# A change to a kernel

A Trainium2 kernel in raw Bass. Each change is traced through the code before it is run; then its result is given, and at the end why.

## The inputs

From the reference program:

~~~python
D_MODEL = 1024
BATCH = 1
SEQ = 256
DEPTH = 2
HEAD_DIM = 64
N_HEADS_A = 4
N_HEADS_B = 4
N_HEADS_C = 4
N_HEADS_D = 4
N_KV_D = 2
DIFF_DIM = HEAD_DIM // 2
IDX_HEADS = 8
IDX_DIM = 64
TOPK_MAX = 256
WINDOW = 128
BLOCK = 128
D_FF = 4 * D_MODEL
D_PLE = 256
ROPE_THETA = 10000.0
EPS = 1e-6
NEG_INF = -1e30
MIX_WIDTH = (N_HEADS_A + N_HEADS_B + N_HEADS_C + N_HEADS_D) * HEAD_DIM
SPLIT_WIDTHS = (
    N_HEADS_A * HEAD_DIM, N_HEADS_A * HEAD_DIM, N_HEADS_A * HEAD_DIM,
    IDX_HEADS * IDX_DIM, IDX_DIM, IDX_HEADS,
    N_HEADS_B * HEAD_DIM, N_HEADS_B * HEAD_DIM, N_HEADS_B * HEAD_DIM,
    N_HEADS_B,
    N_HEADS_C * HEAD_DIM, N_HEADS_C * HEAD_DIM, N_HEADS_C * HEAD_DIM,
    N_HEADS_D * HEAD_DIM, N_KV_D * HEAD_DIM, N_KV_D * HEAD_DIM,
)
D_IN = sum(SPLIT_WIDTHS)
D_MIX = D_MODEL
A_DIM = D_MIX // 4
A_GROUPS = 4
A_CHUNK = 128
B_HEAD_DIM = 128
B_DIM = D_MIX // 2
B_HEADS = B_DIM // B_HEAD_DIM
B_CONV = 4
B_CHUNK = 64
C_HEAD_DIM = 64
C_QBLOCK = 128
def setup_inputs(seed=0):
    out = dict(first_inputs(seed))
    for name, value in second_inputs(seed + 1).items():
        if name != "x":
            out[name + "_2"] = value
    return out
def setup_inputs(seed=0):
    import zlib
    import numpy as np
    out = dict(_drawn_inputs(seed))
    spreads = {}
    factors = {'lambda_q2': 3.304,
     'a_ln_g_2': 25.028,
     'a_ln_b_2': 28.665,
     'a_bs_2': 7.547,
     'b_norm_g_2': 14.982}
    for name, (base, spread) in spreads.items():
        noise = np.random.default_rng([zlib.crc32(name.encode()), seed]).standard_normal(out[name].shape)
        drawn = base * np.exp(spread * noise) if base else spread * noise
        out[name] = __import__('jax').numpy.asarray(drawn.astype(out[name].dtype))
    for name, factor in factors.items():
        out[name] = (out[name] * factor).astype(out[name].dtype)
    return out
~~~

## The kernel

This version passes the check below. Parts that the changes do not touch are left out, as marked.

~~~python
import math
from contextlib import ExitStack
import numpy as np
import concourse.bass as bass
from concourse import mybir
F32 = mybir.dt.float32
F32R = mybir.dt.float32r
I32 = mybir.dt.int32
U32 = mybir.dt.uint32
ALU = mybir.AluOpType
ACT = mybir.ActivationFunctionType
AX_X = mybir.AxisListType.X
P = 128
D = 1024
S = 256
NTB = S // P
KT = D // P
DEPTH = 2
# ... lines 19 to 36 left out
FT2 = FF2 // P
CH2 = 256
NCH2 = FF2 // CH2
NE = 8
N_TAPS = DEPTH * 4 * 12
ALPHA = (2.0 * DEPTH) ** 0.25
# ... lines 43 to 46 left out
HALF = FF2 // 2
# ... lines 48 to 50 left out
CT_N = 2 * NE + 2
PIECES = [(0, 512), (512, 512), (1024, HALF - 1024)]
DVE_AHEAD = 3
# ... lines 54 to 74 left out
    for tb in range(NTB):
# ... lines 76 to 104 left out
        self.sem, self.made, self.seen = sem, 0, {}
# ... lines 106 to 108 left out
def build(nc, at, n_const, const_d, w, out_d):
    ctx = ExitStack()
    def sb(name, shape, dt=F32):
        return ctx.enter_context(nc.sbuf_tensor(name, shape, dt))
    def sig(name):
        return Signal(ctx.enter_context(nc.semaphore(name)))
    def parts_at(name, base, o, shape):
        return nc.alloc_sbuf_tensor_at(name, shape, F32R, offset=base + 4 * o)
    def padded_to(n):
        at_ = (nc.sbuf_base + 31) // 32 * 32
        if at_ % n:
            sb(f"gap_at_{at_}", [P, -at_ % n // 4])
# ... lines 121 to 124 left out
    ring = sb("ring", [P, R, SLOT])
    ring_lo = parts_at("ring_lo", ring_base, 0, [P, R, SLOT])
    ring_hi = sb("ring_hi", [P, H, SLOT], F32R)
    xTh_base = padded_to(LINE)
    xT = sb("xT", [P, 2, KT, S], F32R)
    xTl_base = xTh_base + 4 * KT * S
    xTh, xTl = xT[:, 0], xT[:, 1]
    X = sb("X", [P, NTB, D])
    XN = sb("XN", [P, NTB, D])
    VEC = sb("VEC", [P, 2, D])
    ARENA_N = 17472
    arena_base = padded_to(LINE)
    ARENA = sb("ARENA", [P, ARENA_N])
    AT_ = sb("AT_", [P, 8, P])
    RW = sb("RW", [P, KT, NE])
    RWS = sb("RWS", [P, KT, 2 * NE], F32R)
    RWh, RWl = RWS[:, :, 0:NE], RWS[:, :, NE:]
    C = sb("C", [P, n_const])
    COLS = sb("COLS", [P, N_TAPS + 8])
    SM = sb("SM", [P, 900])
    POS = sb("POS", [P, NTB], I32)
    IDX = sb("IDX", [P, NTB, 8], U32)
# ... lines 147 to 153 stand in the diff
    def c(name):
        o, n = at[name]
        return C[:, o:o + n]
    ident = c("ident")
    small_at = [0]
    def small(n):
        o = small_at[0]
        small_at[0] += n
        assert small_at[0] <= 900
        return SM[:, o:o + n]
    p_bf, p_sink = small(8), small(8)
    p_lam = small(256).rearrange("p (v l d) -> p v l d", v=4, l=2)
    p_sub = small(128).rearrange("p (l d) -> p l d", l=2)
    p_alog, p_dt = small(8), small(8)
    p_bn = small(256).rearrange("p (l d) -> p l d", l=2)
    ssq, ms, rstd = small(2), small(2), small(2)
    posf = small(2)
    nmx = small(8).rearrange("p (b m) -> p b m", b=2)
    rsum = small(8).rearrange("p (b m) -> p b m", b=2)
    esk = small(8).rearrange("p (b m) -> p b m", b=2)
    rinv = small(8).rearrange("p (b m) -> p b m", b=2)
    warm = small(DEPTH)
    nsink = small(4)
    lamt = small(4)
    top8 = small(8)
    gc16, kds8, eg8, bek8 = small(16), small(8), small(8), small(8)
    EGL = small(16).rearrange("p (t h c) -> p t h c", t=2, h=4)
    iws, cums = small(16).rearrange("p (t h) -> p t h", t=2), small(8).rearrange("p (t h) -> p t h", t=2)
    ea4 = small(4)
# ... lines 183 to 188 stand in the diff
    PROJ = ar(0, NTB * D_IN).rearrange("p (t n) -> p t n", t=NTB)
    o = NTB * D_IN
    QKT = ar(o, 21 * S).rearrange("p (b s) -> p b s", b=21)
# ... lines 192 to 212 left out
    LF = sb("LF", [P, NTB, 4])
    GL = sb("GL", [P, NTB, 4])
    BETA = sb("BETA", [P, NTB, 4])
    ROT = sb("ROT", [P, 384])
# ... lines 217 to 225 left out
    JUNK = ar(o - 3584, NTB * D).rearrange("p (t n) -> p t n", t=NTB)
# ... lines 227 to 232 left out
    PLR = ar(0, NTB * D).rearrange("p (t n) -> p t n", t=NTB)
# ... lines 234 to 265 left out
    ALN = sb("ALN", [P, 2, 2, 256])
    hT2h = parts_at("hT2h", arena_base, 0, [P, FT2, S])
    hT2l = parts_at("hT2l", arena_base, FT2 * S, [P, FT2, S])
    HS = ar(2 * FT2 * S, 2 * NTB * CH2).rearrange("p (b t n) -> p b t n", b=2, t=NTB)
    HB2 = ar(2 * FT2 * S + 1024, 2 * NTB * CH2).rearrange("p (b t n) -> p b t n", b=2, t=NTB)
# ... lines 271 to 276 left out
    HST = ar(2 * FT2 * S, 1024).rearrange("p (b m s) -> p b m s", b=2, m=2)
    HBT2 = ar(2 * FT2 * S + 1024, 1024).rearrange("p (b m s) -> p b m s", b=2, m=2)
    hEh = parts_at("hEh", arena_base, 0, [P, FT2, P])
    hEl = parts_at("hEl", arena_base, FT2 * P, [P, FT2, P])
    om = 2 * FT2 * P
    PmR = parts_at("Pm", arena_base, om, [P, NTB, P])
    Pm = PmR[:, :, :].bitcast(F32)
    XG = AT_[:, :, :].rearrange("p k n -> p (k n)")
    PmT = parts_at("PmT", arena_base, om + 256, [P, NTB, P])
# ... lines 286 to 291 stand in the diff
    xgTl = parts_at("xgTl", arena_base, 2 * FT2 * S + 2 * HALF, [P, KT, P])
    e_raw = nc.alloc_sbuf_tensor_at("e_raw", [P, KT, HALF], F32, offset=ring_base)
    e_lo = parts_at("e_lo", ring_base, 0, [P, KT, HALF])
    e_hi = parts_at("e_hi", ring_base, KT * HALF, [P, KT, HALF])
    RK = ar(om + 4608, NTB * CT_N).rearrange("p (t e) -> p t e", t=NTB)
    CW = ar(om + 4608 + 64, NTB * CT_N).rearrange("p (t e) -> p t e", t=NTB)
    LG = ar(om + 4608 + 192, NTB * NE).rearrange("p (t e) -> p t e", t=NTB)
    SELECTED = ar(om + 4608 + 208, 2 * NTB * NE).rearrange("p (w t e) -> p w t e", w=2, t=NTB)
    SEL, OH = SELECTED[:, 0], SELECTED[:, 1]
    TOPV = ar(om + 4608 + 240, NTB * 8).rearrange("p (t e) -> p t e", t=NTB)
    IDXF = ar(om + 4608 + 256, NTB * 8).rearrange("p (t e) -> p t e", t=NTB)
    PR = ar(om + 4608 + 272, NTB * 4).rearrange("p (t e) -> p t e", t=NTB)
# ... lines 304 to 309 stand in the diff
    c_loaded = [sig("first_tables_loaded"), sig("tables_loaded")]
    pos_loaded = sig("positions_loaded")
# ... lines 312 to 333 left out
    dstep, astep, pstep = sig("dve_step"), sig("act_step"), sig("pool_step")
# ... lines 335 to 361 left out
    m_silu, m_hb = sig("e_silu"), sig("e_hidden")
    m_tf, m_th, m_tt = sig("e_t_full"), sig("e_t_high"), sig("e_t_taken")
# ... lines 364 to 371 stand in the diff
    r_g, r_h, r_l = sig("first_gather_half"), sig("first_tokens_high"), sig("first_tokens_low")
    n_use = {"pe": 0, "dve": 0, "act": 0}
# ... lines 374 to 376 left out
    def step(eng, ins, s):
        ins.then_inc(s.sem, 1)
        s.made += 1
        eng.wait_ge(s.sem, s.made)
# ... lines 381 to 435 left out
    def _(sp):
# ... lines 437 to 458 left out
        sp.dma_start(X[:, 0, :], w["x"][0, 0:P, :]).then_inc(x_loaded[0].sem, 16)
        for n, use in enumerate(TILES):
            if n == LEAD:
                sp.dma_start(X[:, 1, :], w["x"][0, P:S, :]).then_inc(x_loaded[1].sem, 16)
# ... lines 463 to 478 left out
        def expert(i, e):
            ds = bass.ds(e, 1)
# ... lines 481 to 497 left out
        for q, (tb, cs) in enumerate([(0, slice(0, D)), (1, slice(0, D // 2)), (1, slice(D // 2, D))]):
# ... lines 499 to 502 left out
    def maps(kind, j=0):
# ... lines 504 to 512 left out
    UNITS = [(kind, j, tb) for tb in range(NTB) for kind, j in (("c", 0), ("c", 1), ("d", 0), ("b", 0), ("a", 0))]
# ... lines 514 to 550 left out
    def _(pe):
# ... lines 552 to 612 left out
        def cols_tile(slots, j, tb, width, bank, groups=range(4), product=product, dst=G):
# ... lines 614 to 619 left out
        def rows_tile(slots, m, ah, al, k0, n, tb, out, groups=range(4), product=product):
# ... lines 621 to 630 left out
        def lead(src, ready, part, banks_of, slots_per_half, tail, after_first=None, ahead=1):
# ... lines 632 to 676 left out
        def first_cols(src, ready, widths, by, times=1, by2=None, ahead=1):
# ... lines 678 to 681 left out
        def chunk_cols(width, banks, by, dst=G):
# ... lines 683 to 755 left out
        def product_tokens(src, ready, by, tail, after_first=None):
# ... lines 757 to 763 left out
        for l in range(DEPTH):
# ... lines 765 to 855 left out
            def masks(u):
                kind, j, tb = UNITS[u]
# ... lines 858 to 867 left out
            def logits(u):
                kind, j, tb = UNITS[u]
# ... lines 870 to 893 left out
            def values(u, taken=None):
                kind, j, tb = UNITS[u]
# ... lines 896 to 1078 left out
        for l in range(DEPTH):
# ... lines 1080 to 1089 left out
            for q, i in enumerate(SEQ2):
                n0, n1 = IN2_CHUNKS[i]
                b = 2 * (q % 2)
                if 1 <= i <= 3:
                    banks_free([b, b + 1])
                    out = G[:, b:b + 2, :].rearrange("p b (m s) -> p (b m) s", m=2)
                    for j in range(2):
                        sh, sl = weights()
                        wh, wl = slot_cols_of(ring_hi, sh, 512), slot_cols_of(ring_lo, sl, 512)
                        for m in range(4):
                            ms_ = slice(m * P, (m + 1) * P)
                            for k in range(4):
                                first = j == 0 and k == 0
# ... lines 1103 to 1327 left out
        token_transposes(X, 1, x_half)
# ... lines 1329 to 1344 left out
        def gather_half(bank, half):
            g4 = G[:, bank, :].rearrange("p (k j) -> p k j", k=4)
            for k in range(4):
                cs = slice((4 * half + k) * P, (4 * half + k + 1) * P)
                for tb in range(NTB):
                    last = pe.matmul(g4[:, k, :], X[:, tb, cs], Pm[:, tb, :], start=(tb == 0), stop=(tb == 1))
# ... lines 1351 to 1355 left out
            last.then_inc(m_g.sem, 1)
        def token_of_slot(bank):
# ... lines 1358 to 1369 stand in the diff
        gather_half(4, 1).then_inc(m_g.sem, 1)
        assert n_use["pe"] == U0
        def expert_pe(i, first=False):
# ... lines 1373 to 1385 left out
            def down_e(hf, c0, c1):
                hi8, lo8 = (a[:, :, :].rearrange("p u n -> p (u n)") for a in (e_hi, e_lo))
                for c_ in range(c0, c1):
                    k, h, o_ = c_ // 2, c_ % 2, 512 * c_
                    if c_ == 0 or (o_ + 511) // HALF > (o_ - 1) // HALF:
                        pe.wait_ge(w_lo.sem, i * UNITS_E + (U0 + (4 + hf) * KT + (o_ + 511) // HALF + 1))
                    kk = hf * JT + k
                    last = product(Sp[:, h, :], hEh[:, kk, :], hEl[:, kk, :], hi8[:, o_:o_ + 512], lo8[:, o_:o_ + 512],
                                   kk == 0, kk == FT2 - 1)
                    if (o_ + 512) // HALF > o_ // HALF:
                        last.then_inc(w_used.sem, 1)
            if first:
# ... lines 1398 to 1400 left out
            for j in range(4 * KT):
                if first and j == 4:
                    pe.wait_ge(m_gd.sem, 1)
                if j == 2 * KT:
                    pe.wait_ge(m_silu.sem, i * 2 + 1)
# ... lines 1406 to 1422 stand in the diff
                    hidden_e(0)
            pe.wait_ge(m_t.sem, i + 1)
# ... lines 1425 to 1432 left out
        with pe.Fori(1, NE) as i:
# ... lines 1434 to 1436 left out
        with pe.If(over > 0):
            with pe.Fori(NE, 2 * NE) as i:
                expert_pe(i)
        n_all = pe.value_load(FLAG[0:1, 1:2], min_val=NE, max_val=2 * NE)
        pe.wait_ge(m_gd.sem, n_all + 1)
        for h in range(2):
            pe.wait_ge(z_l.sem, h + 1)
            cs = slice(h * 512, (h + 1) * 512)
            for tb in range(NTB):
                pe.matmul(G[:, 2 * tb + h, :], PmT[:, tb, :], YBh[:, cs], start=True, stop=False)
                pe.matmul(G[:, 2 * tb + h, :], PmT[:, tb, :], YBl[:, cs], start=False, stop=True).then_inc(z_s.sem, 1)
    @block.scalar
    def _(act):
# ... lines 1450 to 1452 left out
        def high_parts(upto):
            while n_hi[0] < min(upto, U0):
# ... lines 1455 to 1461 left out
                nc.scalar.activation(ring_hi[:, n % H, 0:m], ring[:, n % R, 0:m], ACT.Copy).then_inc(w_hi.sem, 1)
# ... lines 1463 to 1471 left out
        def evac(dst, scale=1.0):
            t1()
            n = dst.free_size()
            nc.scalar.activation(dst, T[1][:, 0:n].rearrange("p (k s) -> p k s", k=dst.shape[1]), ACT.Copy, scale=scale).then_inc(t_taken[1].sem, 1)
        def high_evac(i, dst, bank=None):
            n_x[i] += 1
            act.wait_ge(x_full[i].sem, n_x[i])
            nc.scalar.activation(dst, (T[i] if bank is None else bank)[:, :].rearrange("p (k s) -> p k s", k=dst.shape[1]), ACT.Copy).then_inc(x_hi[i].sem, 1)
# ... lines 1480 to 1487 left out
        def mean_square(src, tb):
            nc.scalar.activation(XN[:, tb, :], src, ACT.Square, scale=D ** -0.5, accum_out=ssq[:, tb:tb + 1]).then_inc(s_ssq.sem, 1)
# ... lines 1490 to 1494 left out
        def mean_square_of_product(tb, src=G):
# ... lines 1496 to 1511 left out
        def heads_evac(dst, bank=T[0], scale=1.0):
            act.wait_ge(p_full.sem, p_full.next("act"))
            n = dst.free_size()
            nc.scalar.activation(dst, bank[:, 0:n].rearrange("p (k s) -> p k s", k=dst.shape[1]), ACT.Copy, scale=scale).then_inc(p_taken.sem, 1)
        def exps(u):
            kind, j, tb = UNITS[u]
# ... lines 1518 to 1525 left out
        def scaled_evac(tb, halves=range(2)):
            for i in halves:
                n_x[i] += 1
                act.wait_ge(x_scaled[i].sem, n_x[i])
                nc.scalar.activation(xTh[:, 4 * i:4 * i + 4, tb * P:(tb + 1) * P], scaled_of(tb, i), ACT.Copy).then_inc(x_hi[i].sem, 1)
        def first_square(tb):
            act.wait_ge(x_loaded[tb].sem, 16)
            nc.scalar.activation(JUNK[:, tb, :], X[:, tb, :], ACT.Square, scale=D ** -0.5, accum_out=ssq[:, tb:tb + 1]).then_inc(s_ssq.sem, 1)
        for l in range(DEPTH):
# ... lines 1535 to 1642 left out
            def hidden_side(ch):
                for m in range(2):
# ... lines 1645 to 1649 left out
                    nc.scalar.activation(HBT[:, ch % 2, 2 * m:2 * m + 2, :], src, ACT.Copy).then_inc(h_side.sem, 1)
            def hidden_high(ch):
                for m in range(2):
                    act.wait_ge(h_made.sem, 2 * (N_HT * l + ch - 2) + m + 1)
                    nc.scalar.activation(hTh[:, 4 * ch + 2 * m:4 * ch + 2 * m + 2, :], HBT[:, ch % 2, 2 * m:2 * m + 2, :], ACT.Copy).then_inc(h_hi.sem, 1)
# ... lines 1655 to 1679 left out
            nc.scalar.activation(PLR[:, 0, :], Sp[:, :, :].rearrange("p b n -> p (b n)"), ACT.Copy).then_inc(a2pe.sem, 1)
            met(1, 3)
            act.wait_ge(w_used.sem, n_use["act"])
            nc.scalar.activation(PLR[:, 1, :], Sp[:, :, :].rearrange("p b n -> p (b n)"), ACT.Copy).then_inc(a2d.sem, 1)
# ... lines 1684 to 1699 left out
        for l in range(DEPTH):
# ... lines 1701 to 1728 left out
            for q, i in enumerate(SEQ2):
# ... lines 1730 to 1744 left out
                elif i <= 3:
                    nc.scalar.activation(PAD[:, 4 * (i - 1) + 2:4 * i, 3:], G[:, b + 1, :].rearrange("p (m s) -> p m s", m=2), ACT.Copy).then_inc(g_act.sem, 1)
                else:
                    o_ = BA2 + (n0 - 2560)
                    nc.scalar.activation(P2[:, 1, o_:o_ + n1 - n0], G[:, b + 1, 0:n1 - n0], ACT.Copy).then_inc(g_act.sem, 1)
# ... lines 1750 to 1784 left out
            nc.scalar.activation(WTs[:, :, :, :], Sp[:, :, :].rearrange("p c (i t) -> p c i t", i=8), ACT.Copy).then_inc(a2pe.sem, 1)
# ... lines 1786 to 1802 left out
            if l == 0:
# ... lines 1804 to 1806 left out
                def low_products(ch):
                    for m in range(2):
# ... lines 1809 to 1812 left out
                        nc.scalar.activation(HBT[:, ch % 2, 2 * m:2 * m + 2, :], ffn_banks(ch, m)[:, :, S:2 * S], ACT.Copy).then_inc(f_side.sem, 1)
                for ch in range(NCH2 + 1):
# ... lines 1815 to 1829 left out
                    if ch > 2:
                        act.wait_ge(f_made.sem, ch - 2)
                        nc.scalar.activation(hT2h[:, 2 * ch - 2:2 * ch, :], HBT2[:, (ch - 1) % 2], ACT.Copy).then_inc(f_hi.sem, 1)
                met(FT2 // 2, 1)
# ... lines 1834 to 1836 left out
        def first_tokens(half):
# ... lines 1838 to 1841 left out
            nc.scalar.activation(xgTh[:, 4 * half:4 * half + 4, :], G[:, 3 + half, :].rearrange("p (k j) -> p k j", k=4), ACT.Copy).then_inc(r_h.sem, 1)
        def gather_act(i):
            act.wait_ge(m_g.sem, i + 1)
# ... lines 1845 to 1851 stand in the diff
                act.wait_ge(e_slot[u].sem, i * (16 * UNITS_E // KT) + 16 * (j // KT + 1))
                act.wait_ge(w_used.sem, i * UNITS_E + (U0 + j - KT + 1))
                nc.scalar.activation(e_hi[:, u, :], e_raw[:, u, :], ACT.Copy).then_inc(w_hi.sem, 1)
            def gates(hf):
                act.wait_ge(w_used.sem, i * UNITS_E + (U0 + (2 * hf + 1) * KT))
                nc.scalar.activation(HSe, G[:, 0:3, :].rearrange("p b n -> p (b n)")[:, 0:HALF], ACT.Silu).then_inc(m_silu.sem, 1)
            def hidden_e(hf):
                act.wait_ge(m_tf.sem, i * 2 + (hf + 1))
                src = G[:, 3:6, :].rearrange("p b (q t) -> p (b q) t", q=4)[:, 0:JT, :]
# ... lines 1861 to 1867 stand in the diff
                    first_tokens(j - 3)
                if first and j == KT - 1:
                    act.wait_ge(d2a.sem, d2a.next("act"))
                    nc.scalar.activation(PR[:, :, 0:1], PR[:, :, 0:1], ACT.Exp).then_inc(a2d.sem, 1)
# ... lines 1872 to 1883 left out
        with act.Fori(1, NE) as i:
            expert_act(i)
        act.wait_ge(m_flag.sem, 1)
        over = act.value_load(FLAG[0:1, 0:1], min_val=0, max_val=1)
        with act.If(over > 0):
# ... lines 1889 to 1894 stand in the diff
        for tb in range(NTB):
            act.wait_ge(f_sum.sem, 2 * tb + 2)
            nc.scalar.activation(ar(2 * FT2 * S + tb * HALF, D), ACC[:, tb, :], ACT.Identity, scale=-1.0 / D, accum_out=mv[:, tb, 0:1]).then_inc(f_mean.sem, 1)
            act.wait_ge(f_mean.sem, tb + 1)
            nc.scalar.activation(ar(2 * FT2 * S + tb * HALF, D), ACC[:, tb, :], ACT.Square, bias=mv[:, tb, 0:1], accum_out=mv[:, tb, 1:2]).then_inc(f_sq.sem, 1)
    TWO_PI = 2 * math.pi
    PI_A = float(np.float32(6.28125))
    PI_B = float(np.float32(TWO_PI - PI_A))
    PI_C = float(np.float32(TWO_PI - PI_A - np.float64(np.float32(TWO_PI - PI_A))))
# ... lines 1904 to 1906 left out
    def _(dve):
# ... lines 1908 to 1910 left out
        def do(ins, s=None):
            step(dve, ins, s or dstep)
        def low_parts(upto):
            while n_lo[0] < min(upto, U0):
# ... lines 1915 to 1918 left out
                v.tensor_tensor(ring_lo[:, n % R, cs], ring[:, n % R, cs], ring_hi[:, n % H, cs].bitcast(F32), ALU.subtract).then_inc(w_lo.sem, 1)
        def low_half(half):
# ... lines 1921 to 1924 left out
            last = v.tensor_tensor(ring_lo[:, n % R, cs], ring[:, n % R, cs], ring_hi[:, n % H, cs].bitcast(F32), ALU.subtract)
# ... lines 1926 to 1934 left out
        def low_evac(i, dst, high, bank=None):
            n_x[i] += 1
            dve.wait_ge(x_hi[i].sem, n_x[i])
            v.tensor_tensor(dst, (T[i] if bank is None else bank)[:, :].rearrange("p (k s) -> p k s", k=dst.shape[1]), high.bitcast(F32), ALU.subtract).then_inc(x_taken[i].sem, 1)
# ... lines 1939 to 1969 left out
        def g_tokens(tb, src=G):
            return src[:, 2 * tb:2 * tb + 2, :].rearrange("p b n -> p (b n)")
        def normed_product(tb, gain, src=G):
# ... lines 1973 to 2002 left out
        def gained(tb):
            for i in range(2):
                dve.wait_ge(x_full[i].sem, n_x[i] + 1)
                v.tensor_tensor(scaled_of(tb, i), T[i][:, :].rearrange("p (k s) -> p k s", k=4),
                                GAIN_T[:, 4 * i:4 * i + 4].unsqueeze(2).to_broadcast([P, 4, P]), ALU.mult).then_inc(x_scaled[i].sem, 1)
            for i in range(2):
# ... lines 2009 to 2011 left out
                v.tensor_tensor(xTl[:, ks, toks], scaled_of(tb, i), xTh[:, ks, toks].bitcast(F32), ALU.subtract).then_inc(x_taken[i].sem, 1)
# ... lines 2013 to 2047 left out
        for l in range(DEPTH):
# ... lines 2049 to 2112 left out
            def maxima(u):
                kind, j, tb = UNITS[u]
# ... lines 2115 to 2120 left out
            def weigh(u):
                kind, j, tb = UNITS[u]
# ... lines 2123 to 2128 left out
            def out(u):
                kind, j, tb = UNITS[u]
# ... lines 2131 to 2201 left out
            def hidden_low(ch):
                for m in range(2):
                    dve.wait_ge(h_hi.sem, 2 * (N_HT * l + ch - 2) + m + 1)
                    ks = slice(4 * ch + 2 * m, 4 * ch + 2 * m + 2)
                    v.tensor_tensor(hTl[:, ks, :], HBT[:, ch % 2, 2 * m:2 * m + 2, :], hTh[:, ks, :].bitcast(F32), ALU.subtract).then_inc(h_lo.sem, 1)
# ... lines 2207 to 2263 left out
        def post_norm(f_of, ready, dst, s, gains_no, s_out=d2p, s_back=p2d, between=None, quarter=False):
# ... lines 2265 to 2296 left out
        for l in range(DEPTH):
# ... lines 2298 to 2423 left out
            for lv in range(1, LEVELS):
# ... lines 2425 to 2436 left out
                if 2 <= lv <= NTB + 1:
# ... lines 2438 to 2442 left out
                    do(v.tensor_tensor(KD[:, cs, :], src, kds8[:, cs].unsqueeze(2).to_broadcast([P, 4, P]), ALU.mult), t_taken[0])
                    if lv == 2:
                        rotation_ended(1)
                if 3 <= lv <= NTB + 2:
# ... lines 2447 to 2450 left out
                    do(v.tensor_tensor(z, z, p_bn[:, l, :].unsqueeze(1).to_broadcast([P, 4, P]), ALU.mult))
# ... lines 2452 to 2462 left out
            def less_state(n):
# ... lines 2464 to 2466 left out
                for hs in PAIRS if n < 3 else (slice(0, 4),):
                    cs = slice(4 * tb + hs.start, 4 * tb + hs.stop)
                    do(v.tensor_tensor(DT[rows, cs, :], VB[rows, cs, :], G[rows, 0, :].rearrange("p (h e) -> p h e", h=4)[:, hs], ALU.subtract), d2pe)
            def next_state(n):
                tb, half = n // 2, n % 2
                behind = STATE[(n + 1) % 2]
                do(v.tensor_tensor(behind, STATE[n % 2], EGL[:, tb, :, half].unsqueeze(2).to_broadcast([P, 4, P]), ALU.mult))
# ... lines 2474 to 2487 left out
            scaled_heads(0)
            less_state(3)
# ... lines 2490 to 2498 stand in the diff
            scaled_heads(1)
            met(0, 3)
# ... lines 2501 to 2503 left out
            if l == 0:
                post_norm(g_tokens, block_sum, X, d2pe, 2 * DEPTH + 2 * l + 1)
            else:
                post_norm(g_tokens, block_sum, X, d2pe, 2 * DEPTH + 2 * l + 1, r_ms, r_root, route_tables, True)
            vec_free.append(d2pe.made)
            if l == 0:
                block_evac(1)
                met(0, LEAD)
                for ch in range(NCH2 + 1):
# ... lines 2513 to 2533 left out
                    if ch > 2:
                        dve.wait_ge(f_hi.sem, ch - 2)
                        v.tensor_tensor(hT2l[:, ks, :], HBT2[:, (ch - 1) % 2], hT2h[:, ks, :].bitcast(F32), ALU.subtract).then_inc(f_lo.sem, 1)
                met(FT2 // 2, 0)
                post_norm(lambda tb: g_tokens(tb, G if tb else Sp), block_sum, X, d2pe, 2 * DEPTH + 2 * l + 2)
                vec_free.append(d2pe.made)
                met(0)
        def route(tb):
            dve.wait_ge(pe2d.sem, pe2d.next("dve"))
            do(v.tensor_reduce(LG[:, tb, :], ROUTE[:, tb, :, :].rearrange("p w e -> p e w"), AX_X, ALU.add))
# ... lines 2544 to 2548 left out
        do(v.tensor_copy(IDXF, IDX[:, :, :]))
        do(v.tensor_tensor(SELECTED, c("iota")[:, 0:NE].unsqueeze(1).unsqueeze(1).to_broadcast([P, 2, NTB, NE]),
                           IDXF[:, :, 0:2].rearrange("p t w -> p w t").unsqueeze(3).to_broadcast([P, 2, NTB, NE]), ALU.is_equal))
        do(v.tensor_tensor(ANY, SEL, OH, ALU.add), d2pe)
        do(v.tensor_scalar(LG, ANY, -1e6, 1e6, ALU.mult, ALU.add))
        do(v.tensor_tensor(PR[:, :, 0:1], TOPV[:, :, 1:2], TOPV[:, :, 0:1], ALU.subtract), d2a)
        dve.wait_ge(pe2d.sem, pe2d.next("dve"))
        do(v.tensor_tensor(RK[:, :, 0:8], LG, COUNTS.rearrange("p (t e) -> p t e", t=2), ALU.add))
        def slots(i):
            for tb in range(NTB):
                last = v.tensor_scalar(PmR[:, tb, :], c("iota"), RK[:, tb, bass.ds(i, 1)], None, ALU.is_equal)
# ... lines 2560 to 2570 stand in the diff
            do(v.tensor_reduce(CNT[:, 0:1], TOTALS, AX_X, ALU.max))
            do(v.tensor_scalar(CNT[:, 1:2], CNT[:, 0:1], float(P), None, ALU.is_gt))
            do(v.tensor_scalar(CNT[:, 2:3], CNT[:, 1:2], float(NE), float(NE), ALU.mult, ALU.add))
            do(v.tensor_copy(FLAG[:, :], CNT[:, 1:3]), m_flag)
            do(v.tensor_scalar(RK[:, :, 8:16], RK[:, :, 0:8], float(P), None, ALU.subtract))
        def token_weights():
            dve.wait_ge(a2d.sem, a2d.next("dve"))
            do(v.tensor_scalar(PR[:, :, 1:2], PR[:, :, 0:1], 1.0, None, ALU.add))
            do(v.reciprocal(PR[:, :, 2:3], PR[:, :, 1:2]))
            do(v.tensor_tensor(PR[:, :, 3:4], PR[:, :, 0:1], PR[:, :, 2:3], ALU.mult))
            for tb in range(NTB):
                do(v.tensor_scalar(CW[:, tb, 1:9], SEL[:, tb, :], PR[:, tb, 2:3], None, ALU.mult))
                do(v.scalar_tensor_tensor(CW[:, tb, 1:9], OH[:, tb, :], PR[:, tb, 3:4], CW[:, tb, 1:9], ALU.mult, ALU.add))
            do(v.tensor_copy(CW[:, :, 9:17], CW[:, :, 1:9]))
        def first_tokens(half):
            dve.wait_ge(r_h.sem, half + 1)
# ... lines 2587 to 2594 stand in the diff
        def tokens_of_slots(i):
            v.tensor_tensor(SLOTS[:, 0:2], Sp[:, 0, 0:1].to_broadcast([P, 2]), c("less"), ALU.add).then_inc(m_u.sem, 1)
            dve.wait_ge(m_u.sem, i + 1)
            v.tensor_scalar(ROWS[:, :], SLOTS[:, 0:1], 0.0, None, ALU.max).then_inc(m_t.sem, 1)
        def expert_dve(i, first=False):
            def low_part(j):
                u = j % KT
                dve.wait_ge(w_hi.sem, i * UNITS_E + (U0 + j + 1))
                v.tensor_tensor(e_lo[:, u, :], e_raw[:, u, :], e_hi[:, u, :].bitcast(F32), ALU.subtract).then_inc(w_lo.sem, 1)
            def gated_e(hf):
                dve.wait_ge(m_silu.sem, i * 2 + (hf + 1))
                dve.wait_ge(w_used.sem, i * UNITS_E + (U0 + (2 * hf + 2) * KT))
                up = G[:, 3:6, :].rearrange("p b n -> p (b n)")[:, 0:HALF]
                v.tensor_tensor(HBe.rearrange("p j q -> p q j"), HSe.rearrange("p (q j) -> p q j", j=JT), up.rearrange("p (q j) -> p q j", j=JT),
                                ALU.mult).then_inc(m_hb.sem, 1)
            def hidden_e(hf):
                dve.wait_ge(m_th.sem, i * 2 + (hf + 1))
                src = G[:, 3:6, :].rearrange("p b (q t) -> p (b q) t", q=4)[:, 0:JT, :]
# ... lines 2613 to 2621 stand in the diff
                if first and j == 2:
                    overflow()
# ... lines 2624 to 2641 stand in the diff
                if j == 2 * KT + 1 + DVE_AHEAD:
                    hidden_e(0)
                if j == 4 * KT - 1 + DVE_AHEAD:
                    gated_e(1)
                if j == 4 * KT + 2 + DVE_AHEAD:
                    hidden_e(1)
                if j == 5 * KT + 2 + DVE_AHEAD:
# ... lines 2649 to 2651 left out
        with dve.Fori(1, NE) as i:
            expert_dve(i)
        over = dve.value_load(FLAG[0:1, 0:1], min_val=0, max_val=1)
        with dve.If(over > 0):
# ... lines 2656 to 2664 stand in the diff
            v.tensor_tensor(YBl[:, cs], Sp[:, h, :], YBh[:, cs].bitcast(F32), ALU.subtract).then_inc(z_l.sem, 1)
        def added(tb, h):
            cs = slice(h * 512, (h + 1) * 512)
            dve.wait_ge(z_s.sem, 2 * h + tb + 1)
            v.scalar_tensor_tensor(ACC[:, tb, cs], G[:, 2 * tb + h, :], CW[:, tb, bass.ds(n_all, 1)], ACC[:, tb, cs],
                                   ALU.mult, ALU.add).then_inc(f_sum.sem, 1)
        def centred_out(tb):
            dve.wait_ge(f_mean.sem, tb + 1)
            do(v.scalar_tensor_tensor(XN[:, tb, :], ACC[:, tb, :], mv[:, tb, 0:1], VEC[:, 0, :], ALU.add, ALU.mult))
        def finished(tb, cs):
            v.scalar_tensor_tensor(XN[:, tb, cs], XN[:, tb, cs], rstd[:, tb:tb + 1], VEC[:, 1, cs], ALU.mult, ALU.add).then_inc(f_out.sem, 1)
        for tb in range(NTB):
# ... lines 2677 to 2682 left out
        finished(0, slice(0, D))
# ... lines 2684 to 2688 left out
    def _(pool):
        g = nc.gpsimd
        def load(dst, src, s=loaded):
# ... lines 2692 to 2694 left out
        def root(tb, src, eps, s):
            step(pool, g.tensor_scalar(ms[:, tb:tb + 1], src, eps, None, ALU.add), pstep)
# ... lines 2697 to 2712 left out
        def asked(dst, src, n, s_in=d2p, s_out=p2d):
            pool.wait_ge(s_in.sem, s_in.next("pool"))
            power(dst, src, n, s_out)
        def rope(x, cos, sin, heads, width, a, b, s=None):
# ... lines 2717 to 2719 left out
            step(pool, g.tensor_tensor(a, xv, cos.unsqueeze(1).to_broadcast([P, heads, width]), ALU.mult), pstep)
            step(pool, g.tensor_tensor(b[:, :, 0:hw], xv[:, :, hw:], sin[:, 0:hw].unsqueeze(1).to_broadcast([P, heads, hw]), ALU.mult), pstep)
            step(pool, g.tensor_tensor(b[:, :, hw:], xv[:, :, 0:hw], sin[:, hw:].unsqueeze(1).to_broadcast([P, heads, hw]), ALU.mult), pstep)
            step(pool, g.tensor_tensor(xv, a, b, ALU.add), s or pstep)
        def gains(q, name, l):
            vec_loaded[q].made += 16
# ... lines 2726 to 2731 stand in the diff
        gains(0, "norm_post_mix", 0)
        for l in range(DEPTH):
            if l:
# ... lines 2735 to 2741 left out
            def sliding(tb):
                rotated(D_Q, 4, 64, tb)
                rotated(D_K, 2, 64, tb)
                for q, col in enumerate((D_K, D_K + 64)):
                    last = g.tensor_copy(IKD[:, 1 + q, tb, :].rearrange("p (r d) -> p r d", r=2),
                                         PROJ[:, tb, col:col + 64].unsqueeze(1).to_broadcast([P, 2, 64]))
# ... lines 2748 to 2771 left out
        for l in range(DEPTH):
# ... lines 2773 to 2779 left out
            for tb in range(NTB):
                pool.wait_ge(o_ms.sem, o_ms.next("pool"))
                cs = slice(4 * tb, 4 * tb + 4)
                step(pool, g.tensor_scalar(ms8[:, cs], ms8[:, cs], 1e-6, None, ALU.add), pstep)
# ... lines 2784 to 2790 left out
            if l + 1 < DEPTH:
                load(WSA, w["a_ws_2"][l + 1].rearrange("g t s -> t g s"), misc_loaded)
            pool.wait_ge(d2pe.sem, vec_free[2 * l])
# ... lines 2794 to 2817 stand in the diff
            power(rstd[:, tb:tb + 1], ms[:, tb:tb + 1], 1, f_p)
    ctx.close()
_INS = ["x", "p", "positions", "w_in", "b_forget", "lambda_q1", "lambda_k1", "lambda_q2", "lambda_k2", "diff_subln",
# ... lines 2821 to 2824 left out
def kernel(**inputs):
# ... lines 2826 to 2830 left out
    for name in _INS:
        a = np.ascontiguousarray(inputs[name])
        arrays[f"in_{name}"] = a
        w[name] = nc.dram_tensor(f"in_{name}", a.shape, mybir.dt.from_np(a.dtype), kind="ExternalInput").ap()
    arrays["shape_tables"] = table
    const_d = nc.dram_tensor("shape_tables", table.shape, F32, kind="ExternalInput").ap()
    out_d = nc.dram_tensor("out", (1, S, D), F32, kind="ExternalOutput").ap()
# ... lines 2838 to 2840 left out
~~~

## The check

Each version is built for the chip and then run in the instruction-level simulator with its race detector on. The run must end, and the outputs must be finite and agree with the reference within bounds. A version can fail by a data race, a semaphore race, a deadlock, NaN or inf, wrong values, a read of memory that it has not written, or a refusal by the build. The simulator fills memory that was never written with NaN and refuses most reads of bytes that still belong to an earlier tile.

## Change 1, to the kernel above

~~~diff
--- before.py
+++ after.py
@@ -147,7 +147,11 @@
     FLAG = sb("FLAG", [P, 2], I32)
     TOKEN = sb("TOKEN", [P, NTB, 2], F32R)
     ROWS = sb("ROWS", [P, 1], U32)
+    YROWS = sb("YROWS", [P, 4 * NTB], U32)
     rows_d = nc.dram_tensor("rows_of_x", (S, D), F32, kind="Internal").ap()
+    Y_ZERO, Y2_ZERO = (NE - 1) * P, NE * P
+    y_d = nc.dram_tensor("rows_of_y", (Y_ZERO + 1, D), F32, kind="Internal").ap()
+    y2_d = nc.dram_tensor("rows_of_later_y", (Y2_ZERO + 1, D), F32, kind="Internal").ap()
     G = ctx.enter_context(nc.psum_tensor("G", [P, 6, 512], F32))
     T = [G[:, 4 + i, :] for i in range(2)]
     Sp = ctx.enter_context(nc.psum_tensor("Sp", [P, 2, 512], F32))
@@ -183,6 +187,7 @@
     ms8, r8 = small(8), small(8)
     bst = small(24).rearrange("p (t n) -> p t n", t=2)
     mv = small(4).rearrange("p (t n) -> p t n", t=2)
+    zeros = small(D // P)
     def ar(o, n):
         assert o + n <= ARENA_N, (o, n)
         return ARENA[:, o:o + n]
@@ -286,6 +291,7 @@
     ACC = ar(om + 512, NTB * D).rearrange("p (t n) -> p t n", t=NTB)
     HSe = ar(2 * FT2 * S, HALF)
     HBe = ar(2 * FT2 * S + HALF, HALF).rearrange("p (j q) -> p j q", j=JT)
+    YB = ar(om + 2560, D)
     YBh = parts_at("YBh", arena_base, om + 2560, [P, D])
     YBl = parts_at("YBl", arena_base, 2 * FT2 * S + 2 * HALF + 1024, [P, D])
     xgTh = parts_at("xgTh", arena_base, om + 3584, [P, KT, P])
@@ -304,6 +310,9 @@
     CNT = ar(om + 4608 + 280, 16)
     SLOTS = ar(om + 4608 + 312, 4)
     ANY = ar(om + 4608 + 296, NTB * NE).rearrange("p (t e) -> p t e", t=NTB)
+    RANKED = ar(om + 4608 + 320, 2 * NTB * NE).rearrange("p (w t e) -> p w t e", w=2, t=NTB)
+    RANK, YROW, YTMP, YFIRST = (ar(om + 4608 + 352 + 2 * NTB * i, 2 * NTB) for i in range(4))
+    YIN = [[XN[:, 0, :], XN[:, 1, :]], [ar(2 * FT2 * S + 2 * HALF + 1024 + tb * D, D) for tb in range(NTB)]]
     ROUTE = G[:, 0:NTB, 0:2 * NE].rearrange("p t (w e) -> p t w e", w=2)
     COUNTS, TOTALS = G[:, 2, 0:2 * NE], G[:, 5, 0:NE]
     x_loaded = [sig("x_loaded0"), sig("x_loaded1")]
@@ -364,8 +373,9 @@
     m_i, m_u, m_t, m_x = sig("e_token_of_slot"), sig("e_slots_known"), sig("e_token_of_slot_taken"), sig("e_token_rows")
     x_stored = sig("rows_of_x_stored")
     m_p, m_g, m_gd, m_ga = sig("e_slots"), sig("e_gathered"), sig("e_gather_taken_dve"), sig("e_gather_taken_act")
-    m_yh, m_y = sig("e_y_high_part"), sig("e_y_taken")
-    m_sc, m_acc = [sig("e_scattered0"), sig("e_scattered1")], sig("tables_cleared_then_e_added")
+    m_yh = sig("e_y_evicted")
+    y_ranked, y_stored, y_zero = sig("rows_of_y_ranked"), sig("zero_row_then_e_y_stored"), sig("later_zero_row_stored")
+    y_in, y2_in, y_added = sig("rows_of_y_landed"), sig("later_rows_of_y_landed"), sig("rows_of_y_added")
     f_sum, f_mean, f_sq = sig("final_sum"), sig("final_mean"), sig("final_squares")
     r_ms, r_root = sig("router_norm_moments"), sig("router_norm_roots")
     z_h, z_l, z_s = sig("last_y_high_part"), sig("last_y_low_part"), sig("last_scattered")
@@ -1358,12 +1368,6 @@
             for tb in range(NTB):
                 last = pe.matmul(Sp[:, bank, 0:2], PmR[:, tb, :], TOKEN[:, tb, :], start=(tb == 0), stop=(tb == 1))
             last.then_inc(m_i.sem, 1)
-        def scatter(tb):
-            for h in range(2):
-                cs = slice(h * 512, (h + 1) * 512)
-                pe.matmul(Sp[:, h, :], PmT[:, tb, :], YBh[:, cs], start=True, stop=False)
-                last = pe.matmul(Sp[:, h, :], PmT[:, tb, :], YBl[:, cs], start=False, stop=True)
-            last.then_inc(m_sc[tb].sem, 1)
         banks_free(range(4))
         pe.wait_ge(m_p.sem, 1)
         gather_half(3, 0).then_inc(r_g.sem, 1)
@@ -1406,17 +1410,9 @@
                 if j == 3 * KT:
                     pe.wait_ge(m_tt.sem, i * 2 + 1)
                 columns_e(j)
-                if j == 3 and not first:
-                    pe.wait_ge(m_y.sem, i)
-                    scatter(0)
-                if j == KT - 1 and not first:
-                    pe.wait_ge(m_acc.sem, 2 * i + 2)
-                    scatter(1)
-                if first and j == KT:
-                    token_of_slot(1)
                 if j == KT + 4:
                     if not first:
-                        pe.wait_ge(m_acc.sem, 2 * i + 3)
+                        pe.wait_ge(m_yh.sem, i)
                     pe.wait_ge(m_p.sem, i + 2)
                     token_of_slot(0)
                 if j == 2 * KT + 1:
@@ -1845,7 +1841,8 @@
             nc.scalar.activation(xgTh[:, :, :], G[:, 0:2, :].rearrange("p b (k j) -> p (b k) j", k=4), ACT.Copy).then_inc(m_ga.sem, 1)
         def result(n):
             act.wait_ge(w_used.sem, n * UNITS_E + U0)
-            nc.scalar.activation(YBh[:, :], Sp[:, :, :].rearrange("p b n -> p (b n)"), ACT.Copy).then_inc(m_yh.sem, 1)
+            act.wait_ge(y_stored.sem, n * 16)
+            nc.scalar.activation(YB, Sp[:, :, :].rearrange("p b n -> p (b n)"), ACT.Copy).then_inc(m_yh.sem, 1)
         def expert_act(i, first=False):
             def high_part(j):
                 u = j % KT
@@ -1861,7 +1858,6 @@
                 nc.scalar.activation(hEh[:, hf * JT:(hf + 1) * JT, :], src, ACT.Copy).then_inc(m_th.sem, 1)
             for j in range(UNITS_E):
                 if j == ACT_AHEAD and not first:
-                    act.wait_ge(m_p.sem, i + 1)
                     result(i)
                 high_part(j)
                 if first and j in (3, 4):
@@ -1889,6 +1885,7 @@
             with act.Fori(NE, 2 * NE) as i:
                 expert_act(i)
         n_all = act.value_load(FLAG[0:1, 1:2], min_val=NE, max_val=2 * NE)
+        act.wait_ge(y_stored.sem, n_all * 16)
         act.wait_ge(w_used.sem, n_all * UNITS_E + U0)
         for h in range(2):
             nc.scalar.activation(YBh[:, h * 512:(h + 1) * 512], Sp[:, h, :], ACT.Copy).then_inc(z_h.sem, 1)
@@ -2490,9 +2487,8 @@
             dilated_out(1)
             met(0, 1)
             def route_tables():
-                do(v.memset(ACC, 0.0), m_acc)
-                do(v.memset(RK, 1e6), m_acc)
-                do(v.memset(CW, 0.0), m_acc)
+                do(v.memset(RK, 1e6))
+                do(v.memset(CW, 0.0))
                 do(v.tensor_copy(TOKEN[:, :, :], c("token").rearrange("p (t n) -> p t n", t=NTB)))
             block_evac(0)
             gated(1)
@@ -2560,11 +2556,9 @@
             last.then_inc(m_p.sem, 1)
         def tokens_low():
             v.tensor_tensor(xgTl[:, :, :], G[:, 0:2, :].rearrange("p b (k j) -> p (b k) j", k=4), xgTh[:, :, :].bitcast(F32), ALU.subtract).then_inc(m_gd.sem, 1)
-        def add_back(i, tb):
-            dve.wait_ge(m_sc[tb].sem, i)
-            dve.wait_ge(m_acc.sem, i * 2 + (tb + 1))
-            v.scalar_tensor_tensor(ACC[:, tb, :], Sp[:, :, :].rearrange("p b n -> p (b n)"), CW[:, tb, bass.ds(i, 1)], ACC[:, tb, :],
-                                   ALU.mult, ALU.add).then_inc(m_acc.sem, 1)
+        def ranks():
+            do(v.tensor_tensor(RANKED, SELECTED, RK[:, :, 0:8].unsqueeze(1).to_broadcast([P, 2, NTB, NE]), ALU.mult))
+            do(v.tensor_reduce(RANK.rearrange("p (w t) -> p w t", w=2), RANKED, AX_X, ALU.add), y_ranked)
         slots(0)
         def overflow():
             dve.wait_ge(pe2d.sem, pe2d.next("dve"))
@@ -2587,8 +2581,6 @@
             hs = slice(4 * half, 4 * half + 4)
             v.tensor_tensor(xgTl[:, hs, :], G[:, 3 + half, :].rearrange("p (k j) -> p k j", k=4), xgTh[:, hs, :].bitcast(F32),
                             ALU.subtract).then_inc(m_gd.sem if half else r_l.sem, 1)
-        def result_low():
-            v.tensor_tensor(YBl[:, :], Sp[:, :, :].rearrange("p b n -> p (b n)"), YBh[:, :].bitcast(F32), ALU.subtract).then_inc(m_y.sem, 1)
         def slots_to_tokens():
             for tb in range(NTB):
                 v.tensor_scalar(PmT[:, tb, :], c("iota"), SLOTS[:, tb:tb + 1], None, ALU.is_equal)
@@ -2613,9 +2605,6 @@
                 ks = slice(hf * JT, (hf + 1) * JT)
                 v.tensor_tensor(hEl[:, ks, :], src, hEh[:, ks, :].bitcast(F32), ALU.subtract).then_inc(m_tt.sem, 1)
             for j in range(UNITS_E):
-                if j == DVE_AHEAD and not first:
-                    dve.wait_ge(m_yh.sem, i)
-                    result_low()
                 low_part(j)
                 if first and j == 0:
                     first_tokens(0)
@@ -2624,18 +2613,14 @@
                     first_tokens(1)
                 if first and j == 2 * KT - 3:
                     token_weights()
-                if j == 3 + DVE_AHEAD and not first:
-                    add_back(i, 0)
+                if first and j == 3 * KT:
+                    ranks()
                 if j == KT - 1 + DVE_AHEAD:
-                    if first:
-                        dve.wait_ge(m_i.sem, 1)
-                        do(v.tensor_tensor(SLOTS[:, 0:2], Sp[:, 1, 0:1].to_broadcast([P, 2]), c("less"), ALU.add))
-                    else:
-                        add_back(i, 1)
-                    slots_to_tokens()
+                    if not first:
+                        slots_to_tokens()
                     slots(i + 1)
                 if j == 2 * KT + DVE_AHEAD - 1:
-                    dve.wait_ge(m_i.sem, i + 2)
+                    dve.wait_ge(m_i.sem, i + 1)
                     tokens_of_slots(i)
                 if j == 2 * KT - 1 + DVE_AHEAD:
                     gated_e(0)
@@ -2656,9 +2641,7 @@
             with dve.Fori(NE, 2 * NE) as i:
                 expert_dve(i)
         n_all = dve.value_load(FLAG[0:1, 1:2], min_val=NE, max_val=2 * NE)
-        dve.wait_ge(m_acc.sem, n_all * 2 + 1)
-        for tb in range(NTB):
-            do(v.scalar_tensor_tensor(ACC[:, tb, :], X[:, tb, :], ALPHA, ACC[:, tb, :], ALU.mult, ALU.add))
+        dve.wait_ge(y_added.sem, 1)
         for h in range(2):
             cs = slice(h * 512, (h + 1) * 512)
             dve.wait_ge(z_h.sem, h + 1)
@@ -2726,6 +2709,7 @@
             pool.dma_start(VEC[:, q, :], w[name][l].partition_broadcast(P)).then_inc(vec_loaded[q].sem, 16)
         def gains_loaded(q):
             pool.wait_ge(vec_loaded[q].sem, vec_loaded[q].made)
+        step(pool, g.memset(zeros, 0.0), pstep)
         pool.wait_ge(c_loaded[0].sem, 16)
         rms()
         pool.wait_ge(w_used.sem, LEAD)
@@ -2794,24 +2778,80 @@
             if l == DEPTH - 1:
                 for tb in range(NTB):
                     pool.dma_start(rows_d[tb * P:(tb + 1) * P, :], X[:, tb, :]).then_inc(x_stored.sem, 16)
+                for dst, s in ((y_d[Y_ZERO:, :], y_stored), (y2_d[Y2_ZERO:, :], y_zero)):
+                    pool.dma_start(dst.rearrange("o (p n) -> (o p) n", p=P), zeros).then_inc(s.sem, 16)
             gains(0, "ln2_g_2", l)
             gains(1, "ln2_b_2", l)
             for q in range(2):
                 gains_loaded(q)
             if l == 0:
                 layer_norm()
+        def rows_stored(i):
+            pool.wait_ge(m_yh.sem, i + 1)
+            dst, b = (y_d, i) if i < NE - 1 else (y2_d, i - (NE - 1))
+            pool.dma_start(dst[b * P:(b + 1) * P, :], YB).then_inc(y_stored.sem, 16)
+        def tokens_times_alpha():
+            for tb in range(NTB):
+                step(pool, g.tensor_scalar(ACC[:, tb, :], X[:, tb, :], ALPHA, None, ALU.mult), pstep)
+        def numbers_of_rows():
+            pool.wait_ge(y_ranked.sem, 1)
+            step(pool, g.tensor_scalar(YROW.rearrange("p (w t) -> p w t", w=2), IDXF[:, :, 0:2].rearrange("p t w -> p w t"), float(P), None, ALU.mult), pstep)
+            step(pool, g.tensor_tensor(YROW, YROW, RANK, ALU.add), pstep)
+            step(pool, g.tensor_scalar(YFIRST, RANK, float(P), None, ALU.is_lt), pstep)
+            step(pool, g.tensor_scalar(YTMP, YROW, float(Y_ZERO), float(Y_ZERO), ALU.min, ALU.subtract), pstep)
+            step(pool, g.tensor_tensor(YTMP, YTMP, YFIRST, ALU.mult), pstep)
+            step(pool, g.tensor_scalar(YTMP, YTMP, float(Y_ZERO), None, ALU.add), pstep)
+            step(pool, g.tensor_copy(YROWS[:, 0:2 * NTB], YTMP), pstep)
+        def numbers_of_later_rows():
+            step(pool, g.tensor_scalar(YTMP, YROW, float(Y_ZERO), None, ALU.is_ge), pstep)
+            step(pool, g.tensor_tensor(YTMP, YTMP, YFIRST, ALU.mult), pstep)
+            step(pool, g.tensor_scalar(RANK, YROW, float(Y_ZERO + Y2_ZERO), None, ALU.subtract), pstep)
+            step(pool, g.tensor_tensor(YTMP, YTMP, RANK, ALU.mult), pstep)
+            step(pool, g.tensor_scalar(YFIRST, YFIRST, -1.0, 1.0, ALU.mult, ALU.add), pstep)
+            step(pool, g.tensor_scalar(RANK, YROW, float(Y2_ZERO), float(Y2_ZERO), ALU.min, ALU.subtract), pstep)
+            step(pool, g.tensor_tensor(RANK, RANK, YFIRST, ALU.mult), pstep)
+            step(pool, g.tensor_tensor(YTMP, YTMP, RANK, ALU.add), pstep)
+            step(pool, g.tensor_scalar(YTMP, YTMP, float(Y2_ZERO), None, ALU.add), pstep)
+            step(pool, g.tensor_copy(YROWS[:, 2 * NTB:], YTMP), pstep)
+        def rows_added(src, q0, s):
+            for w_ in range(2):
+                for tb in range(NTB):
+                    q = q0 + w_ * NTB + tb
+                    g.indirect_dma_start(YIN[w_][tb], None, src, bass.IndirectOffsetOnAxis(YROWS[:, q:q + 1], 0)).then_inc(s.sem, 16)
+            pool.wait_ge(s.sem, 16 * 2 * NTB)
+            for w_ in range(2):
+                for tb in range(NTB):
+                    weight = PR[:, tb, 2 + w_:3 + w_].to_broadcast([P, D])
+                    step(pool, g.tensor_tensor(YIN[w_][tb], YIN[w_][tb], weight, ALU.mult), pstep)
+                    last = g.tensor_tensor(ACC[:, tb, :], ACC[:, tb, :], YIN[w_][tb], ALU.add)
+                    if w_ * NTB + tb < 2 * NTB - 1 or q0:
+                        step(pool, last, pstep)
+            if not q0:
+                last.then_inc(y_added.sem, 1)
         def expert_pool(i):
             pool.wait_ge(m_t.sem, i + 1)
             pool.wait_ge(m_g.sem, i + 1)
             g.indirect_dma_start(XG, None, rows_d, bass.IndirectOffsetOnAxis(ROWS[:, 0:1], 0)).then_inc(m_x.sem, 16)
         pool.wait_ge(x_stored.sem, 16 * NTB)
         for i in range(NE):
+            if i:
+                rows_stored(i - 1)
             expert_pool(i)
+            if i == 1:
+                tokens_times_alpha()
+                numbers_of_rows()
         pool.wait_ge(m_flag.sem, 1)
         over = pool.value_load(FLAG[0:1, 0:1], min_val=0, max_val=1)
         with pool.If(over > 0):
             for i in range(NE, 2 * NE):
+                rows_stored(i - 1)
                 expert_pool(i)
+            numbers_of_later_rows()
+            pool.wait_ge(y_zero.sem, 16)
+            pool.wait_ge(y_stored.sem, 16 * 2 * NE)
+            rows_added(y2_d, 2 * NTB, y2_in)
+        pool.wait_ge(y_stored.sem, 16 * NE)
+        rows_added(y_d, 0, y_in)
         for tb in range(NTB):
             pool.wait_ge(f_sq.sem, tb + 1)
             step(pool, g.tensor_scalar(ms[:, tb:tb + 1], mv[:, tb, 1:2], 1.0 / D, 1e-5, ALU.mult, ALU.add), pstep)
~~~

### Trace

1. Hunks in order.
- 147: adds YROWS [P,8] U32; Y_ZERO=896, Y2_ZERO=1024; DRAM y_d (897 rows), y2_d (1025 rows).
- 183: `zeros = small(8)` in SM.
- 286: YB, an F32 view of ARENA at om+2560, the bytes of YBh.
- 304: RANKED, RANK, YROW, YTMP, YFIRST in ARENA; YIN over XN and the YBl region.
- 364: drops m_y, m_sc, m_acc; adds y_ranked, y_stored, y_zero, y_in, y2_in, y_added.
- 1358, 1406: PE loses scatter and token_of_slot(1); waits m_yh >= i before token_of_slot(0).
- 1845 to 1889: ACT result waits y_stored, writes YB; loses the m_p wait; final wait y_stored >= 16·n_all.
- 2490: ACC memset removed; m_acc increments removed.
- 2560 to 2656: DVE loses add_back, result_low, first SLOTS write; adds ranks(); m_i wait becomes i+1; tail waits y_added.
- 2726, 2794: Pool memset, zero rows, stores of YB, row numbers, gathers, accumulation into ACC.

2. SM total: 16+256+128+16+256+6+2+32+2+4+4+8+40+16+24+4 = 814, plus 16+24+4 = 858, plus 8 = 866, under 900. ARENA offsets need FF2, whose definition is left out. From `e_hi` at KT·HALF and `down_e` walking 2·JT chunks of 512 over 8·HALF, with PIECES and three banks, HALF=1408 and FT2=22 fit. Then om=5632, YB = 8192..9216, RANKED 10560..10592, RANK..YFIRST 10592..10608, below HSe at 11264. SLOTS ends at 10556; no overlap. YIN[1] starts at 11264+2816+1024 = 15104 and ends at 17152 ≤ 17472. xgTl is 14080..15104, disjoint.

3. y_stored counts. The zero row gives 16. rows_stored(i-1) for i=1..7 gives 7 more: 128. result(n) waits 16·n: n=1 needs the zero row; n=2 needs store 0 too. Could store 0 be in flight together with the zero row and fill the count? Store 0 needs m_yh ≥ 1, which follows ACT's wait for 16, so the zero row is done first. Each later store follows result(n), which waited for all earlier stores. One DMA is in flight at a time. Final ACT wait: 16·8 = 128, reached. With overflow: stores 7..14 add 8, total 256 = 16·16, matching both waits. Store targets: i=0..6 into y_d rows 0..895; i=7..14 into y2_d blocks 0..7, rows up to 1023. Bounds hold.

4. m_i count. Earlier the first expert gave two increments; now one per expert, so `i + 1` matches. The first PE writes to Sp bank 0 by token_of_slot(0) in trip i wait m_yh ≥ i, so ACT's read of Sp in result(i) is complete. DVE's read in tokens_of_slots precedes m_t, which PE waits on at `pe.wait_ge(m_t.sem, i + 1)`. result(i) waits w_used for the last down_e matmul. Sp is ordered.

5. Deadlock on Pool order? Trip i: rows_stored(i-1) waits m_yh ≥ i (ACT early in expert i, needing y_stored 16·i, satisfied by trip i-1); expert_pool(i) waits m_t ≥ i+1, needing PE token_of_slot, needing m_yh ≥ i. numbers_of_rows after expert_pool(1) waits y_ranked, raised in expert 0 at j=24, long before. No cycle.

6. PmT. slots_to_tokens is skipped in the first trip. In trip i ≥ 1 it reads SLOTS written by tokens_of_slots(i-1), which describes expert i (PmR from slots(i)). After trip 7 PmT belongs to expert 7, used by the tail with `CW[..., n_all]`: CW[:,8] is expert 7's weight (columns 1:9). Before the change PmT in trip i served scatter in trip i+1 for expert i, the same meaning. Nothing on ACT depends on PmT. PmT is overwritten each trip with no reader until the tail; DVE waits between those writes (m_u) chain them. slots(i+1) rewrites PmR, read by PE token_of_slot in trip i-1; DVE waited m_i for that. In the first trip, slots(1) overwrites PmR read by gather_half; first_tokens waits r_h, which follows ACT's wait on the gathers (lines left out). Ordered as printed.

7. tokens_times_alpha writes ACC (6144..8192) on Pool and reads X. It follows expert_pool(1), which waited m_t ≥ 2 from DVE, downstream of all layer work on those bytes. X was last written before the `vec_free` wait. First read of ACC follows `step`. ACC is fully written, so losing the memset costs nothing.

8. numbers_of_rows reads IDXF and RANK after y_ranked, an increment on DVE's reduce, after `do` steps for IDXF. RANK: RK[0:8] = LG + COUNTS with LG = 0 where selected, so the product selects the slot rank; unselected entries are 1e6·0 = 0. Does RANK start at 0? slots uses `is_equal` with iota on RK, so rank r is slot r, the row of YB. Expert e, rank r<128: YROW = 128e+r; min(·,896)-896, times 1, plus 896 gives YROW for e<7 and 896 for e=7 (tail handles it). Rank ≥128 gives 896. SELECTED order (w,t) matches q = w·NTB+tb. Weights PR 2 and 3 match CW for SEL and OH. PR is written in token_weights (j=13), before ranks (j=24), by `do`.

9. Later rows: expert 7 first pass: YROW-1920+1024 = r, block 0 of y2_d. Overflow tokens of expert e: store index 8+e goes to block e+1, row (e+1)·128 + (r-128) = 128e + r = YROW; clamped to 1024 for e=7. Correct. RANK rewritten after its reads with steps between.

10. Unwritten DRAM: each gather's source covers y_d whole; rows 0..895 and row 896 are written by the `16 * NE` wait. YB rows of empty slots are finite copies of Sp.

11. YIN writes. YIN[0] is XN; earlier XN users are layer work far upstream. YIN[1][0] is 15104..16128 under the name ARENA, the bytes of YBl. Pool gathers after y_stored ≥ 128, which occurs early in expert 7; no expert buffer lies there. DVE writes YBl only after `dve.wait_ge(y_added.sem, 1)`, and y_added rides on the last Pool add after stepped predecessors. Closed. ACT's tail writes YBh after y_stored ≥ 128, so the last read of YB by DMA is done. ACT's tail scratch at 11264 and 12672..13696 misses YIN. centred_out writes XN after y_added.

12. Aliasing by name. YB is written as ARENA, then YBh is written anew by ACT before PE reads it; YBl likewise by DVE. Each name is written before it is read. y_in: four DMAs, one wait for the full 64.

13. Legality. Pool operands are all SBUF. In the added lines Pool tensor_tensor is used with mult and add only, as in rope; the per-row weight is a broadcast operand, not a fused form. tensor_scalar carries is_lt, is_ge and min with immediates, and tensor_copy casts F32 to U32 with exact small integers; the Trainium skill does not say whether Pool accepts these. The zero-row DMA is [128,8] to a contiguous row. In the If branch every add is stepped (q0 set), so the following gathers into YIN are ordered; pstep counts made inside `pool.If` matter next.

14. `step` counts pstep.made in Python. numbers_of_later_rows makes 10 steps and rows_added(q0=4) 8 more, all inside `pool.If(over > 0)`. After the If, rows_added(y_d) steps with `wait_ge(pstep, made)` where made includes those 18. If over = 0 the branch is skipped, pstep holds M, the first mult brings M+1, and Pool waits for M+19. Only Pool increments pstep, so it never arrives. Is over = 0? 512 selections over 8 experts average 64 each; overflow needs more than 128 on one expert, unlikely for random routing. Before the change the If held no step.

15. Weighing: no race or bound fault is certain in steps 2 to 13. Step 14 gives a hang on every schedule when no expert overflows, at the first `step` in rows_added(y_d, 0, y_in); DVE then waits on y_added for ever. A build refusal of Pool operands is possible but unsupported. The forecast is a deadlock.

Verdict before the run: it deadlocks (chance of passing: 10 in 100).

### Result

The version deadlocked.

~~~text
DeadlockException: Deadlock detected!
simulate(): machine quiescent with 40 timeline(s) still parked — deadlock:
  core 0 I-10817: parked on SemWait { wait: SyncWait { sync_type: semaphore, id: 227, ant_name: Some("last_y_low_part"), wait_mode: sem_ge_imm, wait_value: Some(1), wait_reg: None }, receive_overhead_ns: 29 }
  core 0 I-1121: parked on SemWait { wait: SyncWait { sync_type: semaphore, id: 189, ant_name: Some("result_ready"), wait_mode: sem_ge_imm, wait_value: Some(1), wait_reg: None }, receive_overhead_ns: 0 }
  core 0 I-13054: parked on SemWait { wait: SyncWait { sync_type: semaphore, id: 221, ant_name: Some("final_sum"), wait_mode: sem_ge_imm, wait_value: Some(2), wait_reg: None }, receive_overhead_ns: 8 }
[cut]
~~~

## Trying a fix

Step 14 found it: "final_sum" and "last_y_low_part" are parked downstream of y_added, and the printed message is cut before Pool's wait. The branch adds 18 to `pstep.made` even when skipped. One repair is a separate count for the branch; both helpers that step there must then use it.

~~~diff
--- before.py
+++ after.py
@@ -377,4 +377,5 @@
     y_ranked, y_stored, y_zero = sig("rows_of_y_ranked"), sig("zero_row_then_e_y_stored"), sig("later_zero_row_stored")
     y_in, y2_in, y_added = sig("rows_of_y_landed"), sig("later_rows_of_y_landed"), sig("rows_of_y_added")
+    later_step = sig("pool_later_step")
     f_sum, f_mean, f_sq = sig("final_sum"), sig("final_mean"), sig("final_squares")
     r_ms, r_root = sig("router_norm_moments"), sig("router_norm_roots")
@@ -2803,5 +2804,5 @@
             step(pool, g.tensor_scalar(YTMP, YTMP, float(Y_ZERO), None, ALU.add), pstep)
             step(pool, g.tensor_copy(YROWS[:, 0:2 * NTB], YTMP), pstep)
-        def numbers_of_later_rows():
+        def numbers_of_later_rows(pstep):
             step(pool, g.tensor_scalar(YTMP, YROW, float(Y_ZERO), None, ALU.is_ge), pstep)
             step(pool, g.tensor_tensor(YTMP, YTMP, YFIRST, ALU.mult), pstep)
@@ -2814,5 +2815,5 @@
             step(pool, g.tensor_scalar(YTMP, YTMP, float(Y2_ZERO), None, ALU.add), pstep)
             step(pool, g.tensor_copy(YROWS[:, 2 * NTB:], YTMP), pstep)
-        def rows_added(src, q0, s):
+        def rows_added(src, q0, s, pstep):
             for w_ in range(2):
                 for tb in range(NTB):
@@ -2847,10 +2848,10 @@
                 rows_stored(i - 1)
                 expert_pool(i)
-            numbers_of_later_rows()
+            numbers_of_later_rows(later_step)
             pool.wait_ge(y_zero.sem, 16)
             pool.wait_ge(y_stored.sem, 16 * 2 * NE)
-            rows_added(y2_d, 2 * NTB, y2_in)
+            rows_added(y2_d, 2 * NTB, y2_in, later_step)
         pool.wait_ge(y_stored.sem, 16 * NE)
-        rows_added(y_d, 0, y_in)
+        rows_added(y_d, 0, y_in, pstep)
         for tb in range(NTB):
             pool.wait_ge(f_sq.sem, tb + 1)
~~~

The 18 branch steps now count on `later_step`, from zero, and only when the branch runs. `pstep.made` therefore equals the real count on both paths, and the first multiply after the branch can pass. One more semaphore is taken, which likely fits. The Pool operands after the hang are new ground and could hide a race or a wrong row, but steps 8 to 12 hold. Chance of passing: 82 in 100.

The patched version passed the check.

The run confirms that separating the branch's count ends the deadlock, and shows no second fault on the path that ran; the patched version was not run on a chip. It cures the fault without undoing a line of the change. It gives up no overlap and costs one semaphore. The overflow path, with its 18 steps on `later_step`, was likely not run, so its row arithmetic is not proven. No other printed `If` body holds a step.

## Why change 1 failed

`step` adds 1 to `s.made` in Python when the kernel is built and emits `eng.wait_ge(s.sem, s.made)`, whether or not the instruction later runs. A wait after a run-time branch whose value is fixed at build time must therefore count right on every path; here it counted increments that only the taken branch makes. This rule comes from the code. Before the change the branch held only `expert_pool`, with no step. A chip would hang too: the Trainium skill, Debugging Trainium Hangs, names unsatisfiable semaphore waits as a cause of hangs.

The trace in hindsight. Step 14 decided it, and its count holds. It took `over` = 0 from an average of 64 selections per expert; the deadlock, removed by separating the counter, supports that, since a taken branch would have matched the count. Step 13's doubt about `is_lt`, `is_ge`, `min` and the U32 copy on Pool is settled for the build, which accepted them. Step 2 inferred HALF = 1408 and FT2 = 22 with the definition of FF2 left out, and steps 7 and 11 reused them. Step 6 rested on left-out lines for the first `slots(1)`. Step 9's overflow arithmetic was likely not run in the patched version either.

To carry over. When a change adds instructions inside a run-time `If`, check whether they increment a semaphore whose wait values are counted in Python at build time and used again after the branch; recount those later waits once with the branch taken and once with it skipped.
